# A change to a kernel

A Trainium2 kernel in raw Bass. Each change is traced through the code before it is run; then its result is given, and at the end why.

## The inputs

From the reference program:

~~~python
D_MODEL = 1024
BATCH = 1
SEQ = 512
DEPTH = 1
A_HEADS = 8
A_KV_HEADS = 2
A_HEAD_DIM = 64
WINDOW = 128
BLOCK = 128
N_BUCKETS = 32
MAX_DISTANCE = 128
B_HEADS = 4
B_KEY_DIM = 64
B_VAL_DIM = 128
B_RANK = 16
GATE_TAU = 16.0
CHUNK = 64
N_GROUPS = 4
EXPERTS_PER_GROUP = 8
TOP_K = 2
D_EXPERT = 256
EPS = 1e-6
NEG_INF = -1e30
IN_SPLITS = (
    A_HEADS * A_HEAD_DIM,
    A_KV_HEADS * A_HEAD_DIM,
    A_KV_HEADS * A_HEAD_DIM,
    B_HEADS * B_KEY_DIM,
    B_HEADS * B_KEY_DIM,
    B_HEADS * B_VAL_DIM,
    B_HEADS * B_VAL_DIM,
    B_RANK,
    D_MODEL,
    D_MODEL,
)
IN_WIDTH = sum(IN_SPLITS)
kernel_name = "hybrid_swa_gla_hier_moe_encoder"
_drawn_inputs = setup_inputs
def setup_inputs(seed: int = 0) -> dict:
    key = jax.random.key(seed)
    ks = jax.random.split(key, 22)
    f32 = jnp.float32
    def nrm(k, shape, scale):
        return jax.random.normal(k, shape, f32) * scale
    bk = B_HEADS * B_KEY_DIM
    return {
        "x": nrm(ks[0], (BATCH, SEQ, D_MODEL), 1.0),
        "w_in": nrm(ks[1], (DEPTH, D_MODEL, IN_WIDTH), D_MODEL ** -0.5),
        "rel_bias": nrm(ks[2], (N_BUCKETS, A_HEADS), 0.5),
        "attn_sink": nrm(ks[3], (DEPTH, A_HEADS), 0.5),
        "gla_wr_fwd": nrm(ks[4], (DEPTH, B_RANK, bk), B_RANK ** -0.5),
        "gla_br_fwd": nrm(ks[5], (DEPTH, bk), 0.1),
        "gla_wr_bwd": nrm(ks[6], (DEPTH, B_RANK, bk), B_RANK ** -0.5),
        "gla_br_bwd": nrm(ks[7], (DEPTH, bk), 0.1),
        "gla_norm": 1.0 + nrm(ks[8], (DEPTH, B_VAL_DIM), 0.01),
        "w_branch_a": nrm(ks[9], (DEPTH, A_HEADS * A_HEAD_DIM, D_MODEL), (A_HEADS * A_HEAD_DIM) ** -0.5),
        "w_branch_b": nrm(ks[10], (DEPTH, B_HEADS * B_VAL_DIM, D_MODEL), (B_HEADS * B_VAL_DIM) ** -0.5),
        "w_out": nrm(ks[11], (DEPTH, D_MODEL, D_MODEL), D_MODEL ** -0.5),
        "norm_mix": 1.0 + nrm(ks[12], (DEPTH, D_MODEL), 0.01),
        "norm_ffn": 1.0 + nrm(ks[13], (DEPTH, D_MODEL), 0.01),
        "router_group_w": nrm(ks[14], (DEPTH, D_MODEL, N_GROUPS), D_MODEL ** -0.5),
        "router_group_b": nrm(ks[15], (DEPTH, N_GROUPS), 0.01),
        "router_expert_w": nrm(ks[16], (DEPTH, D_MODEL, N_GROUPS * EXPERTS_PER_GROUP), D_MODEL ** -0.5),
        "router_expert_b": nrm(ks[17], (DEPTH, N_GROUPS * EXPERTS_PER_GROUP), 0.01),
        "expert_w_gate": nrm(ks[18], (DEPTH, N_GROUPS, EXPERTS_PER_GROUP, D_MODEL, D_EXPERT), D_MODEL ** -0.5),
        "expert_w_up": nrm(ks[19], (DEPTH, N_GROUPS, EXPERTS_PER_GROUP, D_MODEL, D_EXPERT), D_MODEL ** -0.5),
        "expert_w_down": nrm(ks[20], (DEPTH, N_GROUPS, EXPERTS_PER_GROUP, D_EXPERT, D_MODEL), D_EXPERT ** -0.5),
        "norm_final": 1.0 + nrm(ks[21], (D_MODEL,), 0.01),
    }
def setup_inputs(seed=0):
    import zlib
    import numpy as np
    out = dict(_drawn_inputs(seed))
    spreads = {}
    factors = {'attn_sink': 28.272,
     'gla_br_bwd': 2.861,
     'gla_norm': 17.917,
     'router_group_b': 44.267,
     'router_expert_b': 14.642,
     'norm_final': 30.056,
     'rel_bias': 2.855,
     'norm_ffn': 4.923}
    for name, (base, spread) in spreads.items():
        noise = np.random.default_rng([zlib.crc32(name.encode()), seed]).standard_normal(out[name].shape)
        drawn = base * np.exp(spread * noise) if base else spread * noise
        out[name] = __import__('jax').numpy.asarray(drawn.astype(out[name].dtype))
    for name, factor in factors.items():
        out[name] = (out[name] * factor).astype(out[name].dtype)
    return out
~~~

## The kernel

This version passes the check below. Parts that the changes do not touch are left out, as marked.

~~~python
import math
from contextlib import ExitStack
import numpy as np
import concourse.bass as bass
from concourse import mybir
F32 = mybir.dt.float32
F32R = mybir.dt.float32r
BF16 = mybir.dt.bfloat16
I32 = mybir.dt.int32
U32 = mybir.dt.uint32
ALU = mybir.AluOpType
ACT = mybir.ActivationFunctionType
AX = mybir.AxisListType.X
P = 128
SEQ = 512
D = 1024
NT = SEQ // P
KC = D // P
HEADS, DH = 8, 64
GRP = 4
BKT = 32
MAXD = 128
BAND = 3 * P
GH, GK, GV, RANK = 4, 64, 128, 16
HALF = P // 2
# ... lines 26 to 28 left out
FE = 256
EPS = 1e-6
# ... lines 31 to 38 left out
GW = TOKW // NGRP
GATE_A, GATE_B = TOK0 + TOKW, TOK0 + TOKW + D
SLOTS = 64
PAIRS = EXPERTS // 2
LAST = PAIRS - 2
# ... lines 44 to 46 left out
CONST = {}
# ... lines 48 to 50 left out
    CONST[_name] = (_at, _at + _w)
    _at += _w
CONST_W = _at
IDENT = CONST["ident"][0]
# ... lines 55 to 89 left out
def hybrid_encoder(nc, x, w_in, rel_bias, attn_sink, wr_f, br_f, wr_b, br_b, gla_norm, w_a, w_b, w_out,
# ... lines 91 to 96 left out
    with ctx:
        def sb(name, shape, dt=F32):
            return ctx.enter_context(nc.sbuf_tensor(name, shape, dt))
        def sem(name):
            return ctx.enter_context(nc.semaphore(name))
        def place_at(at, name, width, dt=F32):
            with ExitStack() as gap:
                if at:
                    gap.enter_context(nc.sbuf_tensor(f"below_{name}", [P, at], F32))
                return gap.enter_context(nc.sbuf_tensor(name, [P, width], dt))
        GN_AT = KC * (NG + EXPERTS)
        CST_AT = GN_AT + GV
        fixed = sb("fixed", [P, CST_AT + CONST_W])
        rw = fixed[:, 0:GN_AT].rearrange("p (c n) -> p c n", c=KC)
        gn, cst = fixed[:, GN_AT:CST_AT], fixed[:, CST_AT:]
        K = {n: cst[:, a:b] for n, (a, b) in CONST.items()}
        rb = sb("rb", [P, NG + EXPERTS])
        sink = sb("sink", [P, HEADS])
# ... lines 115 to 120 stand in the diff
        between = sb("between", [P, GH, NT - 1])
        oss, ors = sb("oss", [P, NT, GH]), sb("ors", [P, NT, GH])
        half = sb("half", [P, GH])
        lg = sb("lg", [P, NT, NG + EXPERTS])
        rs = sb("rs", [P, 8, NT])
        selb = sb("selb", [P, NT, EXPERTS], BF16)
        beforeb, onesb = sb("beforeb", [P, P], BF16), sb("onesb", [P, P], BF16)
        place = sb("place", [P, 2 * NT])
        by_pair = sb("by_pair", [P, 2 * NT, PAIRS], F32R)[:, :, :]
# ... lines 130 to 138 left out
        WSLOT = 2 * (3 * D * FE) // P
        PART = WSLOT // 6
        XH, XL = 0, KC * 512
        YA = XL + KC * 512
# ... lines 143 to 157 left out
        bias = v3(place_at(at_, "bias", HEADS * BAND), BAND)
# ... lines 159 to 167 left out
        JOBW = KC * GW
# ... lines 169 to 196 left out
        YB = at_
# ... lines 198 to 214 left out
        x2 = v3(place_at(YB, "x2", NT * D), D)
# ... lines 216 to 245 left out
        EXTRA = (7, 8, 9, 4, 5, 6)
# ... lines 247 to 259 left out
        assert all(arrived[LAST - 1, m_] == 128 for m_ in range(3)) and (LAST - 1) % 4 == 1
        xg_in, xg_extra, xg_last = (place_at(a_, n_, D)[:, :] for a_, n_ in
                                    ((XL + D, "xg"), (MG, "xg_extra"), (YA + WSLOT + (NT - 1) * 2 * D, "xg_last")))
# ... lines 263 to 265 left out
        first_slots = place_at(0, "first_slots", P)[:, :]
        h_silu, h_sb = place_at(SMALL, "h_silu", FE)[:, :], place_at(SMALL + FE, "h_sb", FE)[:, :]
# ... lines 268 to 273 stand in the diff
        owner = v3(place_at(spare, "owner", 2 * SEQ, F32R), SEQ)
        two_rows = place_at(spare + 2 * SEQ, "two_rows", P // 2)[:, :]
        assert spare + 2 * SEQ + P // 2 <= YA + 2 * WSLOT
# ... lines 277 to 283 stand in the diff
        dealt = place_at(SMALL + 768 + 4 * NT, "dealt_slots", P)[:, :]
        lastw = place_at(SMALL + 768 + 4 * NT + P, "last_tokens", 3 + 2 * NT)
        tokf, rel4, wcol = lastw[:, 0:2], v3(lastw[:, 2:2 + 2 * NT], NT), lastw[:, 2 + 2 * NT:3 + 2 * NT]
        bank = [ctx.enter_context(nc.psum_tensor(f"bank{i}", [P, 512], F32)) for i in range(4)]
        mid_rows = ctx.enter_context(nc.psum_tensor("mid_rows", [P, D], F32))
        last_rows = ctx.enter_context(nc.psum_tensor("last_rows", [P, D], F32))
        bank += [mid_rows[:, 0:512], mid_rows[:, 512:D], last_rows[:, 0:512], last_rows[:, 512:D]]
        def rows_of(t):
            return x2[:, t, :] if t < NT - 1 else last_rows[:, :]
        def summed_rows(t):
            return (x2[:, 0, :], x2[:, 1, :], mid_rows[:, :], last_rows[:, :])[t]
# ... lines 295 to 329 left out
        def job_view(w, J):
            n = {"q": 256, "k": P, "tok": GW}[jobs[J][0]]
            at = (J % 2) * JOBW
# ... lines 333 to 363 left out
        def weights(n, m, e, a, b):
            at = ring[EXTRA[2 * m + e] if n is None else place_of[n, m, e]]
            if at is not split:
                return at[:, a:b]
            return at[a // D][:, a % D:a % D + b - a]
        def down_rows(n, e, j, f):
            return weights(n, 2, e, j * D + f * 512, j * D + (f + 1) * 512)
# ... lines 371 to 376 stand in the diff
        items = [(b, kv * GRP + g) for b in range(NT) for kv in range(2) for g in range(GRP)]
        NI = len(items)
# ... lines 379 to 396 left out
        def _(sp):
# ... lines 398 to 412 left out
            def load_rows(t):
                sp.dma_start(x_in[:, t, :], x[t * P:(t + 1) * P, :]).then_inc(s[f"rows_in{t}"], 16)
            def load_first(cs, sem):
                at = TOK0 + GW * jobs[0][1]
                sp.dma_start(raw1_view(cs.start // 4)[:, cs.start % 4:(cs.stop - 1) % 4 + 1, :],
                             w_rows[:, cs, at:at + GW]).then_inc(sem, 16)
# ... lines 419 to 426 left out
            for k in range(2, 2 * len(jobs)):
# ... lines 428 to 442 left out
                else:
                    at = K0 if what[0] == "k" else TOK0 + GW * what[1]
                    n = P if what[0] == "k" else GW
                    sp.dma_start(dst, w_rows[:, cs, at:at + n]).then_inc(raw1_in[k % RAWS], 16)
            def load_unit(u):
# ... lines 448 to 451 left out
                if kind == "gate":
                    at = (GATE_A, GATE_B)[side] + P * j
                    sp.dma_start(dst.rearrange("p (c n) -> p c n", c=KC), w_rows[:, :, at:at + P]).then_inc(to, 16)
                elif kind == "out":
                    sp.dma_start(dst, w_out[j * P:(j + 1) * P, :]).then_inc(to, 16)
                elif side == 0:
                    d4 = dst.rearrange("p (c n) -> p c n", c=4)
                    for kv in range(2):
                        rows = w_a[kv * GRP * DH:(kv + 1) * GRP * DH, 256 * j:256 * (j + 1)]
                        sp.dma_start(d4[kv * DH:(kv + 1) * DH, :, :], rows.rearrange("(g d) n -> d g n", d=DH)).then_inc(to, 16)
# ... lines 462 to 477 left out
            def load_half(q, h):
                pair, m, e = order[q]
                cols = slice(h * PART // 2, (h + 1) * PART // 2)
                sp.dma_start(split[h] if ring[q % R] is split else ring[q % R][:, cols], (g_rows, u_rows, d_rows)[m][:, 2 * pair + e, cols]).then_inc(m_in[pair % 4][m], 16)
            sp.wait_ge(s["lo_done"], LOWS)
            sp.wait_ge(s["zeroed"], 1)
# ... lines 484 to 492 left out
            sp.wait_ge(s["yt_done"], NT)
            sp.wait_ge(s["yt_in"], NT)
# ... lines 495 to 500 stand in the diff
                if k < 12:
                    load_part(k if k < 6 else 1 + k)
# ... lines 503 to 507 left out
                if 8 <= k < 8 + NT:
                    sp.dma_start(x2[:, k - 8, :], x[(k - 8) * P:(k - 7) * P, :]).then_inc(s["res_in"], 16)
# ... lines 510 to 548 left out
            with sp.If(again > 0):
# ... lines 550 to 552 left out
                with sp.Fori(0, ROUNDS - 1) as r:
                    with sp.Fori(0, PAIRS) as j:
                        act_ = sp.value_load(acti[0:1, bass.ds(PAIRS * r + j, 1)], min_val=0, max_val=1)
                        with sp.If(act_ > 0):
                            n = LAST + sp.snap(done, min_val=0, max_val=P)
                            load_extra(j, lambda m: used(m, n - 1))
                            sp.reg_add(done, done, 1)
            sp.wait_ge(s["moe_done"], 1)
            for t in range(NT):
# ... lines 562 to 577 stand in the diff
            roots = [0]
            nc.gpsimd.memset(half[:], -0.5).then_inc(s["mean_done"], 1)
            nc.gpsimd.memset(nil_rows, 0.0).then_inc(s["zeroed"], 1)
            nc.gpsimd.memset(wr3[0:96, :].bitcast(F32), 0.0).then_inc(s["zeroed"], 1)
            def inverse_root(dst, sums, n):
                nc.gpsimd.tensor_scalar(dst, sums, 1.0 / n, EPS, ALU.mult, ALU.add).then_inc(s["mean_done"], 1)
# ... lines 584 to 586 left out
            for t in range(NT):
                pool.wait_ge(s["ssA_done"], t + 1)
                inverse_root(rstd[:, t:t + 1], ss[:, t:t + 1], D).then_inc(s["rstd_done"], 1)
# ... lines 590 to 599 left out
            nc.gpsimd.memset(rT[0:32, :].bitcast(F32), 1.0).then_inc(s["zeroed"], 1)
            nc.gpsimd.memset(rT[32:64, :].bitcast(F32), 0.0).then_inc(s["zeroed"], 1)
            nc.gpsimd.memset(rT[64:96, :].bitcast(F32), 1.0).then_inc(s["zeroed"], 1)
            pool.wait_ge(s["pv_done"], NT)
            pool.wait_ge(s["tokp_done"], NGRP * NT)
            for k, zeros in enumerate((st[0:GK, 0, :], st[GK:P, NT - 1, :])):
                pool.wait_ge(s["zeroed"], k + 5)
                nc.gpsimd.memset(zeros, 0.0).then_inc(s["zeroed"], 1)
            for b in range(NT):
                pool.wait_ge(s["o_sq"], b + 1)
                inverse_root(ors[:, b, :], oss[:, b, :], GV).then_inc(s["rstd_done"], 1)
            for t in range(NT):
                pool.wait_ge(s["ssA_done"], NT + t + 1)
                inverse_root(rstd2[:, t:t + 1], ss2[:, t:t + 1], D).then_inc(s["rstd_done"], 1)
            pool.wait_ge(s["hn_out"], 16 * (ZERO_PIECES + NT))
            pool.wait_ge(s["hT_done"], 2 * NT)
            nc.gpsimd.memset(xg_in, 0.0).then_inc(s["zeroed"], 1)
            pool.wait_ge(s["zeroed"], 8)
# ... lines 618 to 646 left out
            for n in range(LAST):
                if n + 2 < PAIRS - 1:
                    gather(n + 2, n + 2, n % 2, True)
                else:
                    pool.wait_ge(s["dn_done"], 2 * (LAST - 1))
                    nc.gpsimd.memset(xg_last, 0.0).then_inc(s["zeroed"], 1)
                    pool.wait_ge(s["zeroed"], 9)
                    gather(PAIRS - 1, PAIRS - 1, 1, False, xg_last)
                scatter(n, n, n % 2)
            for k in range(2):
                pool.wait_ge(s[f"scattered{k}"], 16 * (LAST // 2))
            again = pool.value_load(acti[0:1, (ROUNDS - 1) * PAIRS:(ROUNDS - 1) * PAIRS + 1], min_val=0, max_val=1)
            with pool.If(again > 0):
# ... lines 660 to 663 left out
                with pool.Fori(0, ROUNDS - 1) as r:
                    with pool.Fori(0, PAIRS) as j:
                        act_ = pool.value_load(acti[0:1, bass.ds(PAIRS * r + j, 1)], min_val=0, max_val=1)
                        with pool.If(act_ > 0):
                            dv = pool.snap(done, min_val=0, max_val=P)
                            n = LAST + dv
                            pool.wait_ge(s["xt_done"], 2 * n)
                            pool.sem_inc(s["pool_step"], 1)
                            gather(PAIRS + PAIRS * r + j, n + 2, 2, False)
                            scatter(PAIRS + PAIRS * r + j, n, 1)
                            pool.wait_ge(s["scattered1"], 16 * dv + 16 * (LAST // 2 + 1))
# ... lines 675 to 680 stand in the diff
        @block.tensor
        def _(pe):
            mm = nc.tensor.matmul
            def tr(out_, in_):
                n = in_.shape[0]
                return nc.tensor.transpose(out_, in_, K["ident"][0:n, 0:n])
# ... lines 687 to 706 left out
            pe.wait_ge(s["zeroed"], 1)
# ... lines 708 to 861 left out
            def whole_decay(b):
                pe.wait_ge(s["la_done"], NT + 2)
                for h in range(GH):
                    at = (h * NT + b) * 2
# ... lines 866 to 910 left out
            def outputs(b):
# ... lines 912 to 919 left out
                for h in range(GH):
                    cols = slice(h * GV, (h + 1) * GV)
                    mm(o[:, cols], S_all[:, b, h * P:(h + 1) * P], tok[:, b, BV_AT + h * GV:BV_AT + (h + 1) * GV],
                       start=True, stop=False, skip_group_check=True)
                    ins = mm(o[:, cols], qdT[:, h, b * P:(b + 1) * P], st[:, b, cols], start=False, stop=True,
                             skip_group_check=True)
# ... lines 926 to 935 left out
            for name, i in PLAN:
# ... lines 937 to 946 left out
                elif name == "turn":
                    turn_qk(i)
                elif name == "scores":
                    scores(i)
                elif name == "upd":
                    updates(i)
                elif name == "out":
                    outputs(i)
                elif name == "ty":
# ... lines 956 to 962 stand in the diff
                               [w[:, (NF + c) % 2, ns] for w in (wh2, wl2)], c == 0, c == KC - 1)
            for c in range(KC - 2):
# ... lines 965 to 992 left out
            def route(t0, t1):
# ... lines 994 to 996 left out
                for c in range(KC):
                    at = (c % 2) * HALF
# ... lines 999 to 1001 left out
            def token_major(t0, t1, n):
                pe.wait_ge(s["lt_out"], n)
                if n == 1:
                    pe.wait_ge(s["cb_done"], 5)
# ... lines 1006 to 1029 left out
            for u in range(NT):
                ins = mm(bank[4][0:1, P:P + EXPERTS], onesb[:, 0:1], selb[:, u, :], start=(u == 0), stop=(u == NT - 1),
                         skip_group_check=True)
# ... lines 1033 to 1041 left out
            for k in range(2 * NT):
                pe.wait_ge(s["hot_done"], 2 * NT + k + 1)
                ins = mm(bank[3][:, TABLE][:, 0:PAIRS], hot[:, k, :], by_pair[:, k, :], start=(k == 0), stop=(k == 2 * NT - 1),
                         skip_group_check=True)
# ... lines 1046 to 1054 left out
            def later_tables():
                pe.wait_ge(s["hot_done"], 8 * NT + 1)
                for k in range(2 * NT):
                    ins_ = mm(bank[3][:, TABLE], hot2[:, k, :], tokens_at[:, k, :], start=(k == 0), stop=(k == 2 * NT - 1),
                              skip_group_check=True)
# ... lines 1060 to 1065 left out
            def turn_first():
                pe.wait_ge(s["gathered0"], 16)
                xv = xg[0].rearrange("p (q c) -> p c q", c=KC)
                for c in range(KC):
                    at = bank[(0, 1, 5, 4)[c // 2]][:, (c % 2 + (2 if c >= 6 else 0)) * P:]
# ... lines 1071 to 1082 left out
            def gate_or_up(n, m, own, k, loads, halved=False):
                pe.wait_ge(m_in[k][m], loads(m))
                for c in range(KC):
                    if m == 0 and c % 2 == 0 and halved:
                        pe.wait_ge(s[("xgt_outA", "xgt_outD")[c // 2 % 2]], c // 4 + 1)
                    if m == 0 and c == 0 and not halved:
                        pe.wait_ge(s["xgt_outA"], n + 2)
                    if m == 0 and c == KC // 2 and not halved:
                        pe.wait_ge(s["xgt_outD"], n + 2)
# ... lines 1092 to 1102 left out
            def down(n, own, k, loads):
# ... lines 1104 to 1107 left out
                for f in range(2):
                    for j in range(2):
                        for e in range(2):
# ... lines 1111 to 1116 stand in the diff
            gate_or_up(0, 0, *weights_of(0), halved=True)
            for n in range(LAST):
# ... lines 1119 to 1130 stand in the diff
                later_tables()
                done = pe.alloc_register("pe_pairs_done")
                pe.reg_mov(done, 0)
                with pe.Fori(0, ROUNDS - 1) as r:
                    with pe.Fori(0, PAIRS) as j:
                        act_ = pe.value_load(acti[0:1, bass.ds(PAIRS * r + j, 1)], min_val=0, max_val=1)
                        with pe.If(act_ > 0):
                            dv = pe.snap(done, min_val=0, max_val=P)
                            n = LAST + dv
# ... lines 1140 to 1145 left out
            def last_turn(i):
                k = (LAST + i) % 2
                pe.wait_ge(s[f"gathered{k}"], 16 * ((LAST + i) // 2 + 1))
# ... lines 1149 to 1179 left out
            def to_tokens(i, f, tt, at, first):
                pe.wait_ge(s["ly_lo"], 2 * i + f + 1)
                for q_ in range(2):
                    ins = mm(bank[at][:, :], owner[:, i, tt * P:(tt + 1) * P],
                             ylast[i][q_][:, f * 512:(f + 1) * 512], start=(first and q_ == 0), stop=(q_ == 1), skip_group_check=True)
                return ins
            def rows_to_tokens(tt, f, at):
                for h in range(2):
                    ins = mm(bank[at][h * P // 2:(h + 1) * P // 2, :], two_rows, zt[:, tt, h, f * 512:(f + 1) * 512],
                             start=False, stop=True, skip_group_check=True)
                return ins
            last_turn(0)
            last_gate_up(0, 0)
            last_gate_up(0, 1)
# ... lines 1194 to 1200 stand in the diff
            last_gate_up(1, 0)
            last_gate_up(1, 1)
            pe.wait_ge(s["f_acc"], 1)
            to_tokens(0, 0, 2, 0, True).then_inc(s["comb_done"], 1)
            pe.wait_ge(s["f_acc"], 2)
            to_tokens(0, 1, 0, 1, True).then_inc(s["comb_done"], 1)
            to_tokens(0, 1, 3, 7, False)
            last_turn_h(1)
            pe.wait_ge(s["f_acc"], 3)
            to_tokens(0, 1, 1, 0, True).then_inc(s["comb_done"], 1)
# ... lines 1211 to 1235 stand in the diff
            steps = [0]
            def step(ins):
                ins.then_inc(s["act_step"], 1)
                steps[0] += 1
                return steps[0]
            act.dma_start(g8, norm_mix.rearrange("(c p) -> c p", p=P)).then_inc(s["norm_in"], 16)
            def squares_x(t):
                act.wait_ge(s[f"rows_in{t}"], 16)
                A(junk[:, :], x_in[:, t, :], ACT.Square, accum_out=ss[:, t:t + 1]).then_inc(s["ssA_done"], 1)
                act.wait_ge(s["ssA_done"], t + 1)
            def first_high(q):
                act.wait_ge((raw1_in[0], raw1_in[1], None, s["second_in"])[q], 16)
                raw, h, _ = first_piece(q)
                A(h, raw, ACT.Copy).then_inc(s["hi_done"], 1)
# ... lines 1250 to 1255 left out
            def split_high(k):
                J = k // 2
# ... lines 1258 to 1265 left out
            def queries(g):
                for v in range(2):
                    rows = slice(v * DH, (v + 1) * DH)
                    A(q2[rows, v * GRP + g, :], bank[g][rows, :], ACT.Copy, scale=DH ** -0.5).then_inc(s["q_hi"], 1)
            def tok_evac(n):
                g, t = TOK_ORDER[n // NT], n % NT
                act.wait_ge(s["tokp_done"], n + 1)
                A(tok[:, t, g * GW:(g + 1) * GW], bank[5 + n % 2][:, 0:GW], ACT.Copy).then_inc(s["tok_out"], 1)
            squares_x(0)
            act.wait_ge(s["gc_done"], 1)
            A(gcol[:], bank[KC - 1][:, 0:KC], ACT.Copy).then_inc(s["gcol_done"], 1)
# ... lines 1277 to 1313 left out
            def exps(i):
# ... lines 1315 to 1323 left out
                A(p_sb[:, i % 2, 0:n], s_sb[:, i % 2, 0:n], ACT.Exp, bias=nmx[:, i % 2:i % 2 + 1],
                  accum_out=den[:, i % 2:i % 2 + 1]).then_inc(s["exp_done"], 1)
# ... lines 1326 to 1398 left out
            def qk_evac(b):
                act.wait_ge(s["gt_done"], 2 * b + 1)
                A(qdT[:, :, b * P:(b + 1) * P], bank[TB[0]][:, :].rearrange("p (h n) -> p h n", h=GH), ACT.Copy,
                  scale=GK ** -0.5).then_inc(s["gt_out"], 1)
# ... lines 1403 to 1410 left out
            def squares(b):
                act.wait_ge(s["o_done"], b + 1)
                for h in range(GH):
                    ins_ = A(la[:, b, h * GV:(h + 1) * GV], bank[TB[b % 2]][:, h * GV:(h + 1) * GV], ACT.Square,
                             accum_out=oss[:, b, h:h + 1])
# ... lines 1416 to 1471 left out
            A(hnT[:, 4:8, P:2 * P], bank[TURNED[1][1]][:, :].rearrange("p (c n) -> p c n", c=4), ACT.Copy).then_inc(s["hnT_outA"], 1)
# ... lines 1473 to 1476 left out
            A(hnT[:, 4:8, 3 * P:], bank[TURNED[3][1]][:, :].rearrange("p (c n) -> p c n", c=4), ACT.Copy).then_inc(s["hnT_outA"], 1)
# ... lines 1478 to 1483 left out
            def first_x():
                act.wait_ge(s["first_done"], 3)
                A(xgT[:, 0:2, :], bank[0][:, 0:2 * P].rearrange("p (c n) -> p c n", c=2), ACT.Copy).then_inc(s["xgt_outA"], 1)
                act.wait_ge(s["xt_done"], 2)
                A(xgT[:, 4:6, :], bank[5][:, 0:2 * P].rearrange("p (c n) -> p c n", c=2), ACT.Copy).then_inc(s["xgt_outA"], 1)
            def x_evac(n):
                act.wait_ge(s["xt_done"], 2 * n + 1)
                A(xgT[:, 0:4, :], bank[0][:, :].rearrange("p (c n) -> p c n", c=4), ACT.Copy).then_inc(s["xgt_outA"], 1)
# ... lines 1492 to 1494 left out
            def y_evac(n, k, waits, weight):
# ... lines 1496 to 1498 left out
                A(y_sb[:, 0:512], bank[4][:, :], ACT.Copy, scale=weight).then_inc(s["y_outA"], 1)
# ... lines 1500 to 1506 left out
            act.wait_ge(s["first_done"], 1)
            act.sem_inc(s["y_outA"], 1)
# ... lines 1509 to 1514 stand in the diff
                done = act.alloc_register("act_pairs_done")
                act.reg_mov(done, 0)
                with act.Fori(0, ROUNDS - 1) as r:
                    with act.Fori(0, PAIRS) as j:
                        act_ = act.value_load(acti[0:1, bass.ds(PAIRS * r + j, 1)], min_val=0, max_val=1)
                        with act.If(act_ > 0):
                            dv = act.snap(done, min_val=0, max_val=P)
                            n = LAST + dv
# ... lines 1523 to 1527 left out
            def last_x(i):
                act.wait_ge(s["lx_done"], 2 * i + 1)
                A(xgT[:, 0:4, :], bank[0][:, :].rearrange("p (c n) -> p c n", c=4), ACT.Copy).then_inc(s["lx_out"], 1)
# ... lines 1531 to 1533 left out
            def last_high(i):
                for f in range(2):
                    act.wait_ge(s["ldn_done"], 2 * i + f + 1)
                    A(ylast[i][0][:, f * 512:(f + 1) * 512], bank[4 + f][:, :], ACT.Copy, scale=wtab[:, LAST + i:LAST + i + 1]
# ... lines 1538 to 1542 left out
            last_silu(1)
            last_high(1)
            act.wait_ge(s["f_acc"], 6)
# ... lines 1546 to 1560 stand in the diff
            steps = [0]
            def step(ins):
                ins.then_inc(s["dve_step"], 1)
                steps[0] += 1
                return steps[0]
            def link(ins):
                dve.wait_ge(s["dve_step"], step(ins))
            def bc(ap, n):
                return ap.unsqueeze(len(ap.shape)).to_broadcast(list(ap.shape) + [n])
            def scaled(t):
                dve.wait_ge(s["rstd_done"], t + 1)
                V.tensor_scalar(x_in[:, t, :], x_in[:, t, :], rstd[:, t:t + 1], None, ALU.mult).then_inc(s["xn_done"], 1)
# ... lines 1573 to 1592 left out
            def queries(g):
                for v in range(2):
                    rows, other = slice(v * DH, (v + 1) * DH), slice((1 - v) * DH, (2 - v) * DH)
# ... lines 1596 to 1623 left out
            for v in range(2):
                rows = slice(v * DH, (v + 1) * DH)
# ... lines 1626 to 1635 left out
            V.tensor_copy(beforeb[:], K["before"]).then_inc(s["cb_done"], 1)
            V.tensor_copy(onesb[:], K["ones"]).then_inc(s["cb_done"], 1)
# ... lines 1638 to 1641 left out
            def maxima(i):
                b, h = items[i]
                kb = key_blocks(b)
                n, at = P * len(kb), P * (kb[0] - b + 1)
# ... lines 1646 to 1746 left out
            def state_forward(k):
                for h in range(GH):
                    cols = slice(h * GV, (h + 1) * GV)
# ... lines 1750 to 1753 left out
            def state_backward(n):
                for h in range(GH):
                    cols = slice(h * GV, (h + 1) * GV)
# ... lines 1757 to 1768 left out
                V.tensor_tensor(both_halves[:, :], K["ident"][:, 0:NG + EXPERTS], K["ident"][:, HALF:BOTH], ALU.add
                                ).then_inc(s["cb_done"], 1)
            def normed_gla(b):
# ... lines 1772 to 1774 left out
                for h in range(GH):
                    cols = slice(h * GV, (h + 1) * GV)
# ... lines 1777 to 1832 left out
            def residual(t):
                if t == 0:
                    dve.wait_ge(s["res_in"], 16 * NT)
                for n in range(2):
                    k = 2 * t + n
                    dve.wait_ge(s["wo_done"], k + 1)
                    cols = slice(n * 512, (n + 1) * 512)
# ... lines 1840 to 1987 left out
            l_ = step(V.tensor_tensor(by_pair, K["iota"][:, 0:PAIRS].unsqueeze(1).to_broadcast([P, 2 * NT, PAIRS]),
                                      bc(pf[:, 1, :], PAIRS), ALU.is_equal))
# ... lines 1990 to 2014 left out
                    V.tensor_scalar(tokens_at[:, k, :], K["iota"], pf[:, 1, k:k + 1], K["tokval"][:, k:k + 1],
                                    ALU.is_equal, ALU.mult).then_inc(s["hot_done"], 1)
# ... lines 2017 to 2021 left out
                    V.tensor_scalar(weights_at[:, k, :], K["iota"], pf[:, 1, k:k + 1],
                                    wts[:, k // NT, k % NT:k % NT + 1], ALU.is_equal, ALU.mult).then_inc(s["hot_done"], 1)
# ... lines 2024 to 2028 left out
                V.tensor_copy(xgT[:, 2:4, :], bank[1][:, 0:2 * P].rearrange("p (c n) -> p c n", c=2)).then_inc(s["xgt_outD"], 1)
                dve.wait_ge(s["xt_done"], 2)
                V.tensor_copy(xgT[:, 6:8, :], bank[4][:, 2 * P:].rearrange("p (c n) -> p c n", c=2)).then_inc(s["xgt_outD"], 1)
            def x_evac(n):
                dve.wait_ge(s["xt_done"], 2 * n + 2)
                V.tensor_copy(xgT[:, 4:8, :], bank[1][:, :].rearrange("p (c n) -> p c n", c=4)).then_inc(s["xgt_outD"], 1)
            def hidden(n):
                dve.wait_ge(s["silu2_done"], n + 1)
                V.tensor_tensor(h_sb, h_silu, bank[2][:, FE:2 * FE], ALU.mult).then_inc(s["h_done"], 1)
# ... lines 2038 to 2040 left out
            def y_evac(n, k, waits, weight):
# ... lines 2042 to 2044 left out
                V.tensor_scalar(y_sb[:, 512:1024], bank[5][:, :], weight, None, ALU.mult).then_inc(s["y_outD"], 1)
# ... lines 2046 to 2064 left out
            link(V.tensor_tensor(by_weight, K["iota"][:, 0:PAIRS].unsqueeze(1).to_broadcast([P, 2 * NT, PAIRS]),
                                      bc(pf[:, 1, :], PAIRS), ALU.is_equal))
            V.tensor_tensor(by_weight, by_weight, bc(wts[:].rearrange("p w t -> p (w t)"), PAIRS), ALU.mult).then_inc(s["hot_done"], 1)
# ... lines 2068 to 2072 left out
            link(V.tensor_tensor(actf[:, 0:nr].rearrange("p (r j) -> p r j", j=PAIRS),
                                 cnt[:, EXPERTS:].unsqueeze(1).to_broadcast([1, ROUNDS - 1, PAIRS]),
                                 K["thr"][0:1, :].rearrange("p (r j) -> p r j", j=PAIRS), ALU.is_gt))
            link(V.tensor_reduce(actf[:, nr:nr + 1], actf[:, 0:nr], AX, ALU.max))
# ... lines 2077 to 2082 stand in the diff
                done = dve.alloc_register("dve_pairs_done")
                dve.reg_mov(done, 0)
                with dve.Fori(0, ROUNDS - 1) as r:
                    with dve.Fori(0, PAIRS) as j:
                        act_ = dve.value_load(acti[0:1, bass.ds(PAIRS * r + j, 1)], min_val=0, max_val=1)
                        with dve.If(act_ > 0):
                            dv = dve.snap(done, min_val=0, max_val=P)
                            n = LAST + dv
# ... lines 2091 to 2100 left out
            def last_owner(i):
                for tt in range(NT):
                    V.tensor_scalar(owner[:, i, tt * P:(tt + 1) * P], K["iota"], rel4[:, i, tt:tt + 1], None, ALU.is_equal
                                    ).then_inc(s["ltab_done"], 1)
            def last_hidden(i):
                dve.wait_ge(s["lsilu_done"], i + 1)
                V.tensor_tensor(h_sb, h_silu, bank[2][:, FE:2 * FE], ALU.mult).then_inc(s["lh_done"], 1)
# ... lines 2108 to 2110 left out
            def last_low(i, f):
                dve.wait_ge(s["ly_hi"], 2 * i + f + 1)
                cols = slice(f * 512, (f + 1) * 512)
                V.scalar_tensor_tensor(out=ylast[i][1][:, cols], in0=bank[4 + f][:, :], scalar=wtab[:, LAST + i:LAST + i + 1],
                                       in1=ylast[i][0][:, cols].bitcast(F32), op0=ALU.mult, op1=ALU.subtract).then_inc(s["ly_lo"], 1)
            def accumulate(n, t, f, at):
                cols = slice(f * 512, (f + 1) * 512)
                dve.wait_ge(s["comb_done"], n)
                V.tensor_tensor(x2[:, t, cols], x2[:, t, cols], bank[at][:, :], ALU.add).then_inc(s["f_acc"], 1)
# ... lines 2120 to 2125 left out
            V.tensor_reduce(two_rows, K["ident"].rearrange("p (c w) -> p c w", w=2), AX, ALU.add).then_inc(s["ltab_done"], 1)
# ... lines 2127 to 2131 left out
            accumulate(1, 0, 0, 0)
            accumulate(2, 1, 0, 1)
            last_hidden(1)
            accumulate(3, 2, 0, 0)
            accumulate(4, 0, 1, 1)
# ... lines 2137 to 2164 stand in the diff
def layout(name, a):
    a = np.ascontiguousarray(a)
    if name.startswith("expert_w"):
        return a.reshape((EXPERTS,) + a.shape[3:])
    if name in ("rel_bias", "norm_final"):
# ... lines 2170 to 2183 left out
~~~

## The check

Each version is built for the chip and then run in the instruction-level simulator with its race detector on. The run must end, and the outputs must be finite and agree with the reference within bounds. A version can fail by a data race, a semaphore race, a deadlock, NaN or inf, wrong values, a read of memory that it has not written, or a refusal by the build. The simulator fills memory that was never written with NaN and refuses most reads of bytes that still belong to an earlier tile.

## Change 1, to the kernel above

~~~diff
--- before.py
+++ after.py
@@ -115,6 +115,7 @@
         gcol = sb("gcol", [P, KC])
         row_norms = sb("row_norms", [P, 6, NT])
         ss, rstd, ss2, rstd2, ss3, rstd3 = (row_norms[:, i_, :] for i_ in range(6))
+        last_ss = sb("last_ss", [P, 2])
         softmax = sb("softmax", [P, 4, 2])
         mx, nmx, den, esk = (softmax[:, i_, :] for i_ in range(4))
         dec = sb("dec", [P, GH, 2 * NT])
@@ -268,6 +269,7 @@
         hT = v3(place_at(SMALL + 2 * FE, "hT", 2 * P), P)
         zt = place_at(YA + WSLOT, "zt", NT * 2 * D)[:, :].rearrange("p (t w n) -> p t w n", t=NT, w=2)
         gfin = place_at(YA + WSLOT + NT * 2 * D, "gfin", D)[:, :]
+        final8 = K["ones"][0:KC, :]
         junk3 = place_at(YA + WSLOT + NT * 2 * D + D, "squares3", D)
         ylast = [[place_at(MG + (2 * i_ + j_) * D, f"ylast{i_}{j_}", D, F32R)[:, :] for j_ in range(2)] for i_ in range(2)]
         spare = YA + WSLOT + NT * 2 * D + 2 * D
@@ -277,7 +279,7 @@
         hot2 = place_at(spare, "hot2", 2 * NT * P, F32R)[:, :].rearrange("p (k n) -> p k n", k=2 * NT)
         tokens_at, weights_at = (place_at(spare + 2 * NT * P, n_, 2 * NT * P, dt_)[:, :].rearrange("p (k n) -> p k n", k=2 * NT)
                                  for n_, dt_ in (("tokens_at", F32R), ("weights_at", F32)))
-        dealt2 = place_at(YA + WSLOT + NT * 2 * D, "dealt_slots2", P)[:, :]
+        dealt2 = place_at(YA + WSLOT + NT * 2 * D + D, "dealt_slots2", P)[:, :]
         assert spare + 4 * NT * P <= YA + 2 * WSLOT
         TABLE, WEIGHTS = slice(256, 384), slice(384, 512)
         wtab = place_at(SMALL + 768 + 4 * NT, "slot_weights", P)[:, :]
@@ -371,6 +373,7 @@
         g_rows = e_gate.rearrange("e (p c) n -> p e (c n)", p=P)
         u_rows = e_up.rearrange("e (p c) n -> p e (c n)", p=P)
         d_rows = e_down.rearrange("e (p j) n -> p e (j n)", p=P)
+        last_squares = {}
         block = ctx.enter_context(nc.Block())
         def key_blocks(b):
             return list(range(max(0, b - 1), min(NT, b + 2)))
@@ -495,6 +498,8 @@
             sp.wait_ge(s["o_sq"], NT)
             sp.wait_ge(s["br_done"], KC)
             sp.dma_start(gffn, norm_ffn.partition_broadcast(P)).then_inc(s["gain_in"], 16)
+            sp.wait_ge(s["cb_done"], 2)
+            sp.dma_start(final8, norm_final.rearrange("(c p) -> c p", p=P)).then_inc(s["gain_in"], 16)
             for u in range(FREE, len(units)):
                 load_unit(u)
                 k = u - FREE
@@ -562,16 +567,18 @@
                 rows = z_dram[2 * P * t:2 * P * (t + 1), :]
                 if t == NT - 1:
                     sp.wait_ge(s["lx_done"], 4)
-                    sp.dma_start(gfin, norm_final.partition_broadcast(P)).then_inc(s["gain_in"], 16)
-                sp.dma_start(zt[:, t], rows.rearrange("(p w) n -> p w n", w=2) if t == 0 else
-                             rows.rearrange("(i p) n -> p i n", i=2)).then_inc(s[f"rows_in{t}"], 16)
+                    for f in range(2):
+                        cols = slice(f * 512, (f + 1) * 512)
+                        sp.dma_start(zt[:, t, :, cols], rows[:, cols].rearrange("(i p) n -> p i n", i=2)
+                                     ).then_inc(s[("rows_in3", "res_in")[f]], 16)
+                else:
+                    sp.dma_start(zt[:, t], rows.rearrange("(p w) n -> p w n", w=2) if t < 2 else
+                                 rows.rearrange("(i p) n -> p i n", i=2)).then_inc(s[f"rows_in{t}"], 16)
             for t in range(NT - 1):
                 sp.wait_ge(s["f_last"], t + 1)
                 sp.dma_start(out[t * P:(t + 1) * P, :], x2[:, t, :]).then_inc(s["out_done"], 16)
-            for f in range(2):
-                cols = slice(f * 512, (f + 1) * 512)
-                sp.wait_ge(s["f_last"], NT + f)
-                sp.dma_start(out[(NT - 1) * P:NT * P, cols], x2[:, NT - 1, cols]).then_inc(s["out_done"], 16)
+            sp.wait_ge(s["f_last"], NT)
+            sp.dma_start(out[(NT - 1) * P:NT * P, 0:512], x2[:, NT - 1, 0:512]).then_inc(s["out_done"], 16)
             sp.wait_ge(s["out_done"], 16 * (NT + 1))
         @block.gpsimd
         def _(pool):
@@ -675,6 +682,8 @@
                             pool.sem_inc(s["pool_step"], 1)
                             pool.reg_add(done, done, 1)
             pool.sem_inc(s["moe_done"], 1)
+            pool.wait_ge(s["rows_in1"], 32)
+            nc.gpsimd.tensor_tensor(zt[:, 1, 0, :], zt[:, 1, 0, :], zt[:, 1, 1, :], ALU.add).then_inc(s["zeroed"], 1)
             for t in range(NT):
                 pool.wait_ge(s["ssA_done"], 2 * NT + t + 1)
                 nc.gpsimd.tensor_tensor(rstd3[:, t:t + 1], rstd3[:, t:t + 1], half[:, 0:1], ALU.pow).then_inc(s["rstd_done"], 1)
@@ -956,7 +965,7 @@
                     turn_y(i)
             def keep_busy(n):
                 for _ in range(n):
-                    mm(bank[0][:, :], onesb[:, :], cst[:, IDENT:IDENT + 256].bitcast(BF16), start=True, stop=True, skip_group_check=True)
+                    mm(bank[0][:, :], onesb[:, :], cst[:, CONST["iota"][0]:CONST["iota"][0] + 256].bitcast(BF16), start=True, stop=True, skip_group_check=True)
             def project(k, c):
                 ts, ns = slice((k // 2) * P, (k // 2 + 1) * P), slice((k % 2) * 512, (k % 2 + 1) * 512)
                 return product(bank[k][:, :], (mgh[:, c, ts], mgl[:, c, ts]),
@@ -1111,6 +1120,13 @@
                             ins = mm(bank[4 + f][e * SLOTS:(e + 1) * SLOTS, :], hT[:, j, e * SLOTS:(e + 1) * SLOTS],
                                      down_rows(own, e, j, f), start=(j == 0), stop=(j == 1), skip_group_check=True)
                     ins.then_inc(s["dn_done"], 1)
+            def final_gain():
+                pe.wait_ge(s["gain_in"], 32)
+                pe.wait_ge(s["xgt_outD"], LAST + 1)
+                for c in range(KC):
+                    ins = mm(bank[c // 4][:, (c % 4) * P:(c % 4 + 1) * P], K["ident"][0:KC, c:c + 1].to_broadcast([KC, P]),
+                             final8, start=True, stop=True, skip_group_check=True)
+                ins.then_inc(s["ltab_done"], 1)
             def weights_of(n):
                 return n, n % 4, lambda m: arrived[n, m]
             turn_first()
@@ -1119,12 +1135,15 @@
                 gate_or_up(n, 1, *weights_of(n))
                 if n + 1 < LAST:
                     turn_x(n + 1, (n + 1) % 2, (n + 1) // 2 + 1)
+                else:
+                    final_gain()
                 turn_h(n)
                 if n + 1 < LAST:
                     gate_or_up(n + 1, 0, *weights_of(n + 1))
                 if n == 0:
                     slot_weights()
                 down(n, *weights_of(n))
+            pe.wait_ge(s["gain_in"], 34)
             pe.wait_ge(s["act_done"], 1)
             again = pe.value_load(acti[0:1, (ROUNDS - 1) * PAIRS:(ROUNDS - 1) * PAIRS + 1], min_val=0, max_val=1)
             with pe.If(again > 0):
@@ -1194,7 +1213,7 @@
             last_turn(1)
             last_turn_h(0)
             last_down(0)
-            pe.wait_ge(s["ltab_done"], NT)
+            pe.wait_ge(s["ltab_done"], NT + 1)
             to_tokens(0, 0, 0, 0, True).then_inc(s["comb_done"], 1)
             to_tokens(0, 0, 1, 1, True).then_inc(s["comb_done"], 1)
             to_tokens(0, 0, 3, 6, False)
@@ -1211,25 +1230,24 @@
             pe.wait_ge(s["f_acc"], 4)
             to_tokens(0, 1, 2, 1, True).then_inc(s["comb_done"], 1)
             last_down(1)
-            pe.wait_ge(s["ltab_done"], 2 * NT + 1)
+            pe.wait_ge(s["ltab_done"], 2 * NT + 2)
             to_tokens(1, 0, 0, 2, True).then_inc(s["comb_done"], 1)
-            to_tokens(1, 0, 1, 3, True)
+            to_tokens(1, 0, 1, 3, True).then_inc(s["comb_done"], 1)
             to_tokens(1, 0, 3, 6, False)
             pe.wait_ge(s["mid_in"], 1)
             to_tokens(1, 0, 2, 4, False)
-            pe.wait_ge(s["rows_in1"], 32)
-            rows_to_tokens(1, 0, 3).then_inc(s["comb_done"], 1)
             pe.wait_ge(s["f_acc"], 6)
             to_tokens(1, 1, 0, 1, True).then_inc(s["comb_done"], 1)
-            to_tokens(1, 1, 1, 0, True)
+            to_tokens(1, 1, 1, 0, True).then_inc(s["comb_done"], 1)
             to_tokens(1, 1, 3, 7, False)
-            rows_to_tokens(1, 1, 0).then_inc(s["comb_done"], 1)
             pe.wait_ge(s["mid_in"], 2)
             to_tokens(1, 1, 2, 5, False)
-            for tt, banks in ((2, (4, 5)), (3, (6, 7))):
-                pe.wait_ge(s[f"rows_in{tt}"], 32)
-                for f in range(2):
-                    rows_to_tokens(tt, f, banks[f]).then_inc(s["comb_done"], 1)
+            for tt, f, at in ((2, 0, 4), (2, 1, 5), (3, 0, 6), (3, 1, 7)):
+                if (tt, f) == (3, 1):
+                    pe.wait_ge(s["res_in"], 16 * (NT + 1))
+                elif f == 0:
+                    pe.wait_ge(s[f"rows_in{tt}"], 32)
+                rows_to_tokens(tt, f, at).then_inc(s["comb_done"], 1)
         @block.scalar
         def _(act):
             A = nc.scalar.activation
@@ -1509,6 +1527,8 @@
             first_x()
             for n in range(LAST):
                 act_body(n, (n + 1) % 2, (n + 1) // 2 if n >= 1 else None, following=(n < LAST - 1))
+            act.wait_ge(s["ltab_done"], 1)
+            A(gfin[:, 0:512], bank[0][:, :], ACT.Copy).then_inc(s["gain_in"], 1)
             act.wait_ge(s["act_done"], 1)
             again = act.value_load(acti[0:1, (ROUNDS - 1) * PAIRS:(ROUNDS - 1) * PAIRS + 1], min_val=0, max_val=1)
             with act.If(again > 0):
@@ -1546,15 +1566,29 @@
             for f in range(2):
                 act.wait_ge(s["ly_lo"], 2 + f + 1)
                 A(mid_rows[:, f * 512:(f + 1) * 512], x2[:, 2, f * 512:(f + 1) * 512], ACT.Copy).then_inc(s["mid_in"], 1)
-            for t in range(NT):
+            for t in range(NT - 1):
                 if t < 2:
-                    act.wait_ge(s["f_acc"], 9 + t)
+                    act.wait_ge(s["f_acc"], (8, 10)[t])
                 else:
-                    act.wait_ge(s["comb_done"], (12, 14)[t - 2])
+                    act.wait_ge(s["comb_done"], 12)
                 if t >= 1:
                     act.wait_ge(s["ssA_done"], 2 * NT + t)
                 act.wait_ge(s["act_step"], step(A(junk3[:, :], summed_rows(t), ACT.Square, accum_out=ss3[:, t:t + 1])))
                 A(rstd3[:, t:t + 1], ss3[:, t:t + 1], ACT.Copy, scale=1.0 / D, bias=EPS).then_inc(s["ssA_done"], 1)
+            act.wait_ge(s["ssA_done"], 3 * NT - 1)
+            for f in range(2):
+                act.wait_ge(s["comb_done"], 13 + f)
+                cols = slice(f * 512, (f + 1) * 512)
+                last_squares[f] = step(A(junk3[:, cols], last_rows[:, cols], ACT.Square, accum_out=last_ss[:, f:f + 1]))
+                act.wait_ge(s["act_step"], last_squares[f])
+                if f == 0:
+                    act.wait_ge(s["act_step"], step(A(last_ss[:, 0:1], last_ss[:, 0:1], ACT.Copy, scale=1.0 / D, bias=EPS)))
+            A(rstd3[:, NT - 1:NT], last_ss[:, 1:2], ACT.Identity, scale=1.0 / D, bias=last_ss[:, 0:1]).then_inc(s["ssA_done"], 1)
+            act.wait_ge(s["rstd_done"], 4 * NT)
+            act.wait_ge(s["f_acc"], 12)
+            A(x2[:, NT - 1, 512:D], x2[:, NT - 1, 512:D], ACT.Copy, scale=rstd3[:, NT - 1:NT]).then_inc(s["act_step"], 1)
+            act.wait_ge(s["act_step"], steps[0] + 1)
+            act.dma_start(out[(NT - 1) * P:NT * P, 512:D], x2[:, NT - 1, 512:D]).then_inc(s["out_done"], 16)
         @block.vector
         def _(dve):
             V = nc.vector
@@ -2077,6 +2111,8 @@
             V.tensor_copy(acti[:, 0:nr + 1], actf[:, 0:nr + 1]).then_inc(s["act_done"], 1)
             for n in range(LAST):
                 dve_body(n, (n + 1) % 2, (n + 1) // 2 if n >= 1 else None, following=(n < LAST - 1))
+            dve.wait_ge(s["ltab_done"], 1)
+            V.tensor_copy(gfin[:, 512:D], bank[1][:, :]).then_inc(s["gain_in"], 1)
             again = dve.value_load(acti[0:1, nr:nr + 1], min_val=0, max_val=1)
             with dve.If(again > 0):
                 later_tables()
@@ -2137,28 +2173,40 @@
             last_turned(1)
             accumulate(5, 1, 1, 0)
             accumulate(6, 2, 1, 1)
-            def add_row(i):
-                return step(V.tensor_tensor(x2[:, 0, :], x2[:, 0, :], zt[:, 0, i, :], ALU.add))
+            def add_row(t, i):
+                return step(V.tensor_tensor(x2[:, t, :], x2[:, t, :], zt[:, t, i, :], ALU.add))
             def final_norm(t):
                 dve.wait_ge(s["rstd_done"], 3 * NT + t + 1)
-                for cols in ([slice(0, D)] if t < NT - 1 else [slice(0, 512), slice(512, D)]):
-                    V.scalar_tensor_tensor(out=x2[:, t, cols], in0=summed_rows(t)[:, cols], scalar=rstd3[:, t:t + 1],
-                                           in1=gfin[:, cols], op0=ALU.mult, op1=ALU.mult).then_inc(s["f_last"], 1)
+                V.scalar_tensor_tensor(out=x2[:, t, :], in0=summed_rows(t), scalar=rstd3[:, t:t + 1], in1=gfin,
+                                       op0=ALU.mult, op1=ALU.mult).then_inc(s["f_last"], 1)
+            def last_gain(f):
+                cols = slice(f * 512, (f + 1) * 512)
+                dve.wait_ge(s["act_step"], last_squares[f])
+                V.tensor_tensor(x2[:, NT - 1, cols], last_rows[:, cols], gfin[:, cols], ALU.mult).then_inc(s["f_acc"], 1)
             dve.wait_ge(s["rows_in0"], 32)
             dve.wait_ge(s["f_acc"], 6)
-            first_row = add_row(0)
+            first_row = add_row(0, 0)
             last_low(1, 0)
             dve.wait_ge(s["dve_step"], first_row)
-            second_row = add_row(1)
+            second_row = add_row(0, 1)
             last_low(1, 1)
             dve.wait_ge(s["dve_step"], second_row)
             accumulate(7, 0, 0, 2)
+            dve.wait_ge(s["zeroed"], 10)
+            third_row = add_row(1, 0)
+            accumulate(9, 0, 1, 1)
+            dve.wait_ge(s["dve_step"], third_row)
             accumulate(8, 1, 0, 3)
-            accumulate(9, 0, 1, 1)
             accumulate(10, 1, 1, 0)
-            dve.wait_ge(s["gain_in"], 32)
-            for t in range(NT):
-                final_norm(t)
+            dve.wait_ge(s["gain_in"], 34)
+            final_norm(0)
+            final_norm(1)
+            last_gain(0)
+            last_gain(1)
+            final_norm(2)
+            dve.wait_ge(s["rstd_done"], 4 * NT)
+            dve.wait_ge(s["f_acc"], 12)
+            V.tensor_scalar(x2[:, NT - 1, 0:512], x2[:, NT - 1, 0:512], rstd3[:, NT - 1:NT], None, ALU.mult).then_inc(s["f_last"], 1)
 _INS = ["x", "w_in", "rel_bias", "attn_sink", "gla_wr_fwd", "gla_br_fwd", "gla_wr_bwd", "gla_br_bwd", "gla_norm",
         "w_branch_a", "w_branch_b", "w_out", "norm_mix", "norm_ffn", "router_group_w", "router_group_b",
         "router_expert_w", "router_expert_b", "expert_w_gate", "expert_w_up", "expert_w_down", "norm_final"]
~~~

### Trace

1. Hunks in order.
- `last_ss` [P,2] added in SBUF.
- `final8` is a view of eight partitions of `K["ones"]`.
- `dealt2` moves by D, from the start of `gfin` to the start of `junk3`.
- `last_squares` dict.
- SP: a second early DMA counted on `gain_in`.
- SP tail: `zt` rows for t=1 become `(p w)`; t=3 splits over `rows_in3`/`res_in`; the output tail is split.
- Pool: an add inside `zt[:,1]`, counted on `zeroed`.
- PE: `keep_busy` reads from iota; `final_gain` into banks 0/1; `ltab_done` and `comb_done` renumbered.
- ACT/DVE: `gfin` copies, new final sums.

2. `zeroed`. Increments: nil_rows 1, wr3 2, rT 3 to 5, two `zeros` 6 and 7, xg_in 8, xg_last once (only n=LAST-1 takes the else) 9. The new add makes 10, and DVE waits 10. Its input waits `rows_in1` 32, which is the x load plus the zt load. `moe_done` is raised before that wait, so SP is not blocked.

3. Is the t=1 layout right? `two_rows` sums partitions 2c and 2c+1 into token h*64+c, so token r owns z rows 2r and 2r+1. With `(p w)`, `zt[p,1,0]+zt[p,1,1]` is the same sum. DVE adds plane 0 once through `add_row(1, 0)`. Correct.

4. `comb_done` and `f_acc`. PE: 7 is (row 0, f 0, bank 2), 8 is (1,0,bank 3), 9 is (0,1,bank 1), 10 is (1,1,bank 0), 11 and 12 row 2, 13 and 14 row 3. DVE runs `accumulate` 7, 9, 8, 10, so `f_acc` 8 means row 0 is complete and 10 means row 1 is. ACT waits `(8, 10)[t]`, which matches. `third_row` is waited for before `accumulate(8,...)`. For 9 and 10 PE reuses banks 0 and 1 only after `f_acc` 6.

5. Row 3. `last_gain(f)` waits `last_squares[f]`, so ACT and DVE do not touch bank 6 or 7 together; PE's write to bank 7 sits beside ACT's read of bank 6, different banks. `f_acc` reaches 12 after both gains. ACT and DVE then wait `rstd_done` 16. Pool's last root needs `ssA_done` 12, from the Identity. DVE issues both gains before its own wait for `f_acc` 12, and neither the Squares nor the Identity waits for a gain, so there is no cycle. The dict is filled in the scalar block, which precedes the vector block. `f_last` is 3+1=4; `out_done` is 3+1 from SP plus 1 from ACT, 80.

6. `last_ss`: column 0 is squared, waited for, scaled and waited for; column 1 is waited for before the Identity reads it. `act.wait_ge(s["ssA_done"], 3 * NT - 1)` is 11, after t=2. `steps[0] + 1` matches the extra plain increment.

7. `final_gain`: each matmul selects row c of `final8` and repeats it over 128 partitions, into columns (c%4)*P of bank c//4. Banks 0 and 1 were drained: `gate_or_up(LAST-1, 0)` waited `xgt_outA` and `xgt_outD` at LAST+1. Reuse of those banks follows `pe.wait_ge(s["gain_in"], 34)`. `ltab_done`: PE's 1 precedes DVE's 9 since DVE waits for it first, giving NT+1 and 2*NT+2. Agrees.

8. Does `gfin` overwrite live weights? The ring map is left out. The old `dealt2` lay in the same PART and was used by the later-rounds branch, so that PART is not one of the extras. If it held down weights of pair LAST-1, `gfin[:,0:512]` would be the j=0, f=0 columns and `gfin[:,512:D]` the j=0, f=1 columns, matching the half each engine evacuates. The waits in `y_evac` are left out. No fault is shown.

9. `final8` overwrites part of `K["ones"]` after `cb_done` 2, the copy into `onesb` on the printed increments. `keep_busy` is moved away. Other readers of `K["ones"]`, and the constant widths after iota, are left out.

10. `gain_in`. First `sp.dma_start(gffn, ...).then_inc(s["gain_in"], 16)`, then `sp.wait_ge(s["cb_done"], 2)`, then `sp.dma_start(final8, ...).then_inc(s["gain_in"], 16)`. Does anything make `gffn` land before `final8` is issued? `cb_done` is raised by DVE's constant copies and says nothing about `gffn`. So both DMAs may be in flight on one semaphore.

11. Who waits in between? Before the change the counts were 16 for `gffn` and 32 for `gfin`, the latter issued only after `lx_done` 4. The reader of `gffn` is left out, but it works long before `gfin` was loaded, so a wait for `gffn` on this semaphore can only have been for at most 16. No hunk alters such a wait.

12. Can that 16 now be met by other increments? The Trainium skill's DMA page states that completion is not FIFO per issuing engine and that two DMAs in flight sharing a semaphore can fill each other's count. `final8` has 8 partitions, so at most 8 engines carry it, and the sequencer posts the remaining increments at once. `final8` is also 4 KiB against a 512 KiB broadcast. Unless something else orders its engine behind `gffn`, a wait at 16 can therefore pass on `final8`'s increments with `gffn` still landing. The printed code avoids this pattern elsewhere: `rows_in{t}` is one semaphore per load, and `res_in` is waited for only at its total, 16*NT.

13. The new waits at 32 and 34 are totals and safe; PE's 32 precedes ACT's and DVE's increments, which need `final_gain`. Only the earlier 16 may be exposed.

14. Weighing. The arithmetic, bank order and final counts hold. The one open fault is `gain_in` carrying two unordered DMAs beneath an unchanged wait for the first. That wait is not printed, which leaves some doubt, but `gffn` has no other printed completion signal. The forecast is a semaphore race on `gain_in`, with a pass as the alternative.

Verdict before the run: it fails with a semaphore race (chance of passing: 36 in 100).

### Result

The version passed the check. It also gave the right result on a Trainium2 chip.

## Why change 1 passed

A near version failed with a data race:

~~~text
PsumBankConflict: PSUM bank conflict (core 0): Activation READ(last_rows) and the earlier DVE READ(last_rows) both use PSUM bank 6, partitions 0-31, and nothing orders them: the earlier instruction is DVE instruction #609 and engine Activation is only synchronized with DVE instructions through #606.
Prior Instruction I-6344 : DVE TensorTensor wait:S[comb_done]>=13 out=[dt.float32@x2_set+3072:[[4096, 128], [1, 512]]] in=[dt.float32@last_rows_set:[[1024, 128], [1, 512]], dt.float32@gfin_set:[[1024, 128], [1, 512]]] op=AluOpType.mult  update:S[f_acc]++1
[cut]
~~~

From that version to this one:

~~~diff
--- before.py
+++ after.py
@@ -374,4 +374,5 @@
         u_rows = e_up.rearrange("e (p c) n -> p e (c n)", p=P)
         d_rows = e_down.rearrange("e (p j) n -> p e (j n)", p=P)
+        last_squares = {}
         block = ctx.enter_context(nc.Block())
         def key_blocks(b):
@@ -1579,5 +1580,6 @@
                 act.wait_ge(s["comb_done"], 13 + f)
                 cols = slice(f * 512, (f + 1) * 512)
-                act.wait_ge(s["act_step"], step(A(junk3[:, cols], last_rows[:, cols], ACT.Square, accum_out=last_ss[:, f:f + 1])))
+                last_squares[f] = step(A(junk3[:, cols], last_rows[:, cols], ACT.Square, accum_out=last_ss[:, f:f + 1]))
+                act.wait_ge(s["act_step"], last_squares[f])
                 if f == 0:
                     act.wait_ge(s["act_step"], step(A(last_ss[:, 0:1], last_ss[:, 0:1], ACT.Copy, scale=1.0 / D, bias=EPS)))
@@ -2180,5 +2182,5 @@
             def last_gain(f):
                 cols = slice(f * 512, (f + 1) * 512)
-                dve.wait_ge(s["comb_done"], 13 + f)
+                dve.wait_ge(s["act_step"], last_squares[f])
                 V.tensor_tensor(x2[:, NT - 1, cols], last_rows[:, cols], gfin[:, cols], ALU.mult).then_inc(s["f_acc"], 1)
             dve.wait_ge(s["rows_in0"], 32)
~~~

The riskiest place is the last token block: ScalarE squares `last_rows` while VectorE multiplies the same PSUM banks by `gfin`. In the near version `last_gain` opened with `dve.wait_ge(s["comb_done"], 13 + f)`, the same signal that the Square waits for. Both reads of bank 6 could then start once PE had finished. The message names exactly this: DVE I-6344, a TensorTensor waiting `comb_done>=13` that reads `last_rows`, against an Activation READ of bank 6, partitions 0-31. That the Activation is the Square is likely, since its id is cut.

The deciding rule comes from the message and from the Trainium skill's PSUM page: two engines on one bank and quadrant collide even when both only read.

This version stores `last_squares[f] = step(A(...))`, and DVE waits `s["act_step"]` for that number, so each gain follows its own Square. In the printed lines `act_step` is raised by ACT alone, in waited steps, so the number cannot be met early. For f=1 the Square reads bank 7 while DVE may read bank 6, which are different banks. There is no cycle: the Squares wait for `comb_done` and for earlier ACT work, never for `last_gain`.

The chip result was also right; no chip run of the near version is shown.

The trace in hindsight. Step 5 closed the real risk with the right line. Steps 10 to 12 turned the forecast. They saw correctly that `gffn` and `final8` count on one `gain_in` and that `sp.wait_ge(s["cb_done"], 2)` does not make `gffn` land. Step 11 then supplied a reader's wait, "can only have been for at most 16", from left-out code, and step 14 let it outweigh the printed lines. The old counts suggest that wait, but no printed line shows it, and the check reported no race. Step 12 also misdescribes two semaphores that it offers as contrast: `rows_in{t}` counts an `x` load and later a `zt` load, as step 2 says, and after this change `res_in` counts a fifth load, for which PE waits at `16 * (NT + 1)`.

The printed waits on `gain_in` are 32 on PE and 34 on PE and DVE. The two DMAs give 32 and the ACT and DVE copies of `gfin` make 34, so each waits for a total. That printed count supported a pass.

What orders the unseen reader of `gffn` is not printed. The DMA page's warning about two transfers on one semaphore still stands, and neither passing run proves that spot safe on every chip schedule. The other counts hold on recount.

To carry over. When a change makes a second engine read a PSUM bank, check that one reader waits for the other's completion and not merely for the matmul both depend on, since two reads of one bank and quadrant also collide.
